# A change to a kernel

A Trainium2 kernel in raw Bass. Each change is traced through the code before it is run; then its result is given, and at the end why.

## The inputs

From the reference program:

~~~python
D_MODEL = 1024
BATCH = 1
SEQ = 512
DEPTH = 1
ATTN_HEADS = 8
ATTN_KV_HEADS = 2
ATTN_HEAD_DIM = 64
Q_PER_KV = ATTN_HEADS // ATTN_KV_HEADS
WINDOW = 128
ATTN_BLOCK = WINDOW
ATTN_WIDTH = ATTN_HEADS * ATTN_HEAD_DIM
KV_WIDTH = ATTN_KV_HEADS * ATTN_HEAD_DIM
HGRN_HEADS = 4
HGRN_KEY_DIM = 128
HGRN_VAL_DIM = 128
HGRN_WIDTH = HGRN_HEADS * HGRN_VAL_DIM
HGRN_KEY_WIDTH = HGRN_HEADS * HGRN_KEY_DIM
HGRN_CHUNK = 32
MIX_WIDTH = ATTN_WIDTH + HGRN_WIDTH
IN_SPLITS = [ATTN_WIDTH, KV_WIDTH, KV_WIDTH, HGRN_KEY_WIDTH, HGRN_KEY_WIDTH, HGRN_WIDTH, HGRN_WIDTH]
IN_WIDTH = sum(IN_SPLITS)
N_GROUPS = 4
EXPERTS_PER_GROUP = 8
N_EXPERTS = N_GROUPS * EXPERTS_PER_GROUP
TOP_K = 2
EXPERT_FF = D_MODEL // 4
NORM_EPS = 1e-6
NEG_INF = -1e30
CTX_LEN = 256
GRID_W = 64
SGU_WIDTH = 1024
SGU_GROUPS = 8
SGU_GROUP_DIM = SGU_WIDTH // SGU_GROUPS
CHUNK = 128
TINY_DIM = 64
ATTN_BLOCK_2 = 128
ROPE_BASE = 10000.0
NA_HEADS = 16
NA_HEAD_DIM = 32
NA_WIDTH = NA_HEADS * NA_HEAD_DIM
def setup_inputs(seed=0):
    out = dict(first_inputs(seed))
    for name, value in second_inputs(seed + 1).items():
        if name != "x":
            out[name + "_2"] = value
    return out
def setup_inputs(seed=0):
    import zlib
    import numpy as np
    out = dict(_drawn_inputs(seed))
    spreads = {}
    factors = {'ln1_pre': 2.955,
     'ln1_post': 3.207,
     'ln2_post': 13.303,
     'attn_out_norm': 3.31,
     'hgrn_lb': 8.0,
     'hgrn_out_norm': 3.701,
     'b_router_group': 8.0,
     'b_router_expert': 3.698,
     'b_in_2': 15.474,
     'sgu_ln_b_2': 82.647,
     'na_rpb_2': 29.793,
     'attn_sinks': 8.0,
     'ctx_2': 25.84,
     'b_ada_2': 3.023,
     'sgu_ln_g_2': 9.554,
     'sgu_b_s_2': 9.303,
     'c_ctx_2': 6.795,
     'tiny_w_o_2': 3.37,
     'b_router_2': 3.001}
    for name, (base, spread) in spreads.items():
        noise = np.random.default_rng([zlib.crc32(name.encode()), seed]).standard_normal(out[name].shape)
        drawn = base * np.exp(spread * noise) if base else spread * noise
        out[name] = __import__('jax').numpy.asarray(drawn.astype(out[name].dtype))
    for name, factor in factors.items():
        out[name] = (out[name] * factor).astype(out[name].dtype)
    return out
~~~

## The kernel

This version passes the check below. Parts that the changes do not touch are left out, as marked.

~~~python
import concourse.bass as bass
from concourse import mybir
from contextlib import ExitStack
F32 = mybir.dt.float32
F32R = mybir.dt.float32r
BF16 = mybir.dt.bfloat16
I32 = mybir.dt.int32
U32 = mybir.dt.uint32
ALU = mybir.AluOpType
ACT = mybir.ActivationFunctionType
AXX = mybir.AxisListType.X
EPS = 1e-6
# ... lines 13 to 24 left out
class Book:
    def __init__(self, make):
        self.make, self.counting, self.sems, self.stages = make, True, {}, []
    def sem(self, name):
        if self.counting:
            return None
        if name not in self.sems:
            self.sems[name] = self.make(name)
        return self.sems[name]
class Stage:
# ... lines 35 to 37 left out
    def up(self, who, *key, by=1):
# ... lines 39 to 43 left out
        return self.book.sem(f"{self.name}_{who}"), by
    def to(self, *key):
# ... lines 46 to 48 left out
        return self.book.sem(f"{self.name}_{who}"), value
class Waits:
    def __init__(self, eng):
        self.eng, self.seen = eng, {}
    def wait_ge(self, sem, value):
        if sem is not None and self.seen.get(id(sem), 0) < value:
            self.eng.wait_ge(sem, value)
            self.seen[id(sem)] = value
# ... lines 57 to 86 left out
def build(nc, a, out):
    ctx = ExitStack()
    with ctx:
# ... lines 90 to 93 left out
        psum = [ctx.enter_context(nc.psum_tensor(f"ps{i}", [128, 512], F32))[:, :] for i in range(8)]
        banks = Ring(book, "bank", psum)
# ... lines 96 to 121 left out
        ident = mem(128)
# ... lines 123 to 207 left out
        def pe_turn(pe, w, st, tag, k, srcs, out, nt=4, order=None):
# ... lines 209 to 211 left out
            for t in range(nt):
                z = pe.transpose(b.ap[:, t * 128:(t + 1) * 128], srcs(t), ident)
            z.then_inc(*st.up("pe", tag, "T", k))
        def sp_weight(sp, w, st, i, src, n, out, order=None):
# ... lines 216 to 279 left out
        def act_first(act, w):
            for i, (dst, src) in enumerate(((vec1, a["vec1"]), (ident, a["ident"]), (vec2, a["vec2"]))):
# ... lines 282 to 307 left out
        def sp_ada(sp, w, n, order=None):
# ... lines 309 to 338 left out
        def pe_ada_fold(pe, w, n, order=None):
# ... lines 340 to 343 left out
            for c in range(4):
                z = pe.transpose(b.ap[:, c * 128:(c + 1) * 128], MS[n % 2][:, c * 128:(c + 1) * 128], ident)
# ... lines 346 to 360 left out
        def dve_diag(dve, w, st, tag, layer, sec, G, need=()):
# ... lines 362 to 365 left out
            for c in range(8):
                col = MOD[:, (sec * 8 + c) * width:(sec * 8 + c) * width + 1]
                dve.tensor_scalar(G[:, c * 128:(c + 1) * 128], ident, col, None, ALU.mult).then_inc(
# ... lines 369 to 842 left out
        def pe_turn1(pe, w, n):
            P = PP[n % 2]
            for hp in range(4):
# ... lines 846 to 849 left out
                for hh in range(2):
                    for part in (0, 1) if n else (1,):
                        z = pe.transpose(b.ap[:, (hh * 2 + part) * 128:(hh * 2 + part + 1) * 128],
                                         P[:, 2 * hp + hh, part * 128:(part + 1) * 128], ident)
# ... lines 854 to 897 left out
        def pe_head(pe, w, h):
# ... lines 899 to 902 left out
            for t in range(4):
                z = pe.transpose(b.ap[:, t * 128:(t + 1) * 128], E3[:, h, t * 128:(t + 1) * 128], ident)
# ... lines 905 to 1036 left out
        def pe_tile_turn(pe, w, st, t, xn, nt=4):
            for half in range(2):
# ... lines 1039 to 1042 left out
                for c in range(4):
                    k = 4 * half + c
                    z = pe.transpose(b.ap[:, c * 128:(c + 1) * 128], xn[:, t, k * 128:(k + 1) * 128], ident)
# ... lines 1046 to 1056 left out
        def pe_tile_major(pe, w, st, t, halves=range(2)):
            for half in halves:
# ... lines 1059 to 1062 left out
                for c in range(4):
                    z = pe.transpose(b.ap[:, c * 128:(c + 1) * 128], ht3[:, 4 * half + c, t * 128:(t + 1) * 128], ident)
# ... lines 1065 to 1182 left out
        def pe_token_major(pe, w, st):
            for t in range(4):
                for half in range(2):
# ... lines 1186 to 1188 left out
                    for c in range(4):
                        z = pe.transpose(b.ap[:, c * 128:(c + 1) * 128], ht3[:, 4 * half + c, t * 128:(t + 1) * 128], ident)
# ... lines 1191 to 1328 left out
        class Experts:
            def __init__(self, tag, E, V, K, S, mask, maskr, weights, H, gu, dn, Y):
# ... lines 1331 to 1347 left out
                if S == E:
                    self.lxg, self.lyb, self.lpb = XG[0:2], YB[2:4], [v[:, 0:512] for v in PBT[0:2]]
                    self.lxb, self.lhb, self.ltb = ([v[:, 0:n] for v in b] for b, n in ((XB, 512), (HB, 128), (TB, 128)))
                else:
                    self.lxg, self.lyb, self.lxb = ([X[:, o + 512 * j:o + 512 * j + 512] for j in range(2)] for o in (0, 1024, 2048))
# ... lines 1353 to 1445 left out
        def pe_loop_tables(pe, w, x):
# ... lines 1447 to 1450 left out
            pe.matmul(b.ap[:, 0:128], bc(x.oe, [128, 128]), ident, start=True, stop=True)
            pe.matmul(b.ap[:, 128:256], bc(x.base, [128, 128]), ident, start=True, stop=True).then_inc(*x.st.up("pe", "tabs"))
# ... lines 1453 to 1498 left out
        def pool_gather(pool, w, x, u):
# ... lines 1500 to 1504 left out
            pool.indirect_dma_start(XG[u % NX], None, x.H, bass.IndirectOffsetOnAxis(ap=GI[:, u:u + 1], axis=0),
                                    bounds_check=1023, oob_is_err=False).then_inc(*x.st.up(f"xg{u % NX}", "xg", u, by=16))
# ... lines 1507 to 1512 left out
        def pe_xrows(pe, w, x, e):
            for v in range(x.V):
# ... lines 1515 to 1518 left out
                w.wait_ge(*x.st.to("xg", u))
                for c in range(4):
                    z = pe.transpose(b.ap[:, c * 128:(c + 1) * 128], XG[u % NX][:, c * 128:(c + 1) * 128], ident)
# ... lines 1522 to 1532 left out
        def sp_expert(sp, w, x, e, parts=range(3)):
# ... lines 1534 to 1592 left out
        def pe_hidden(pe, w, x, e):
# ... lines 1594 to 1597 left out
            for v in range(x.V):
                z = pe.transpose(b.ap[:, v * 128:(v + 1) * 128], HB[e % 2][:, v * 128:(v + 1) * 128], ident)
# ... lines 1600 to 1682 left out
        def act_experts(act, w, x, lo, hi):
            if lo == 0:
                act_xrows(act, w, x, 0)
            for e in range(lo, hi + 1):
                if e < hi:
                    act_gate(act, w, x, e)
                if e < hi and e + 1 < x.E:
                    act_xrows(act, w, x, e + 1)
                if x.V == 1:
                    act_ctx(act, w, e)
        def dve_first_masks(dve, w, x):
            dve_mask(dve, w, x, 0)
            for q in range(NP4):
                if q == 0 and x.V == 1:
                    dve_tokens(dve, w, x, 0, "nt")
                if q + 1 < NP4:
                    dve_mask(dve, w, x, q + 1)
                if q or x.V == 2:
                    dve_tokens(dve, w, x, q, "nt")
        def dve_numbered(dve, w, x):
            dve_counts(dve, w, x)
            dve_ranks(dve, w, x)
            dve_weight_parts(dve, w, x)
        def dve_experts(dve, w, x, L, lo, hi):
            for e in range(lo, hi + 1):
                if e > lo:
                    dve_hidden(dve, w, x, e - 1)
                if e < hi:
                    dve_gate(dve, w, x, e)
                if e == 0:
                    for q in range(NP4):
                        dve_rows(dve, w, x, q)
                    dve_mask(dve, w, x, NP4)
                    if x.V == 2:
                        dve_gate_halves(dve, w, x)
                q = x.pair_at(e) if e < hi else None
                if q is not None:
                    if q + 1 < x.NP:
                        dve_mask(dve, w, x, q + 1)
                    dve_tokens(dve, w, x, q, "nr")
                    dve_rows(dve, w, x, q)
                if e > lo:
                    for v in range(x.V):
                        dve_down(dve, w, x, x.V * (e - 1) + v)
                if x.V == 2 and e in (8, 10, 12, 14):
                    dve_base(dve, w, (e - 8) // 2)
                if e == 1:
                    dve_loop_tables(dve, w, x)
                elif e == 2:
                    dve_loop_tabs(dve, w, x)
                if e == x.F - 3:
                    dve_further_masks(dve, w, x, L)
                if e == x.F - 2:
                    dve_further_tokens(dve, w, x, L)
                if x.V == 1:
                    dve_g2(dve, w, e)
                    dve_ctx(dve, w, e)
        def pool_clear(pool, w, x, need):
            for key in need:
                w.wait_ge(*key)
            pool.memset(XGALL, 0.0).then_inc(*x.st.up("pool", "clear"))
        def pool_experts(pool, w, x, L, lo, hi):
            ahead = NX // x.V
            for u in range(NX if lo == 0 else 0):
                pool_gather(pool, w, x, u)
            for e in range(lo, hi):
                if e + ahead < x.E:
                    for v in range(x.V):
                        pool_gather(pool, w, x, x.V * (e + ahead) + v)
                if e == x.F - 1:
                    pool_further_fetches(pool, w, x, L)
                for v in range(x.V):
                    pool_scatter(pool, w, x, x.V * e + v)
        def sp_experts(sp, w, x, lo, hi):
            for e in range(lo, hi):
                sp_expert(sp, w, x, e)
        class Further:
            def __init__(self, x):
                self.x, self.st = x, stage("f" + x.tag)
            def sem(self, name):
# ... lines 1763 to 1774 stand in the diff
            return i * (2 * KV) + (KV * j + step + 1 + PREV)
        def further_base(dve, x, e, n, at_):
            return dve.tensor_tensor(LTMP[:, 4 * n:4 * n + 4].unsqueeze(2), x.posq[:, :, bass.ds(e, 1)],
                                     bc(at_.unsqueeze(1), [128, 4, 1]), ALU.subtract)
        def further_mask(dve, x, n):
            return dve.tensor_tensor(cut(x.lpb[n], 4), bc(iotaD[:, 0:128].unsqueeze(1), [128, 4, 128]),
                                     bc(LTMP[:, 4 * n:4 * n + 4].unsqueeze(2), [128, 4, 128]), ALU.is_equal)
        def number_at(n):
            return psum[2][:, 8 * n + 16:8 * n + 22]
        def further_number(pe, x, n, e):
            return pe_mm(pe, [(cut(x.lpb[n], 4)[:, t, :], x.RW[:, t, bass.ds(e, 1), :].rearrange("p e j -> p (e j)"))
                              for t in range(4)], number_at(n), check=True)
        def further_place(dve, n):
            return dve.tensor_scalar(LPL[:, n:n + 1], number_at(n)[:, 0:1], HK[:, 0:1], None, ALU.add)
        def further_token(dve, n):
            return dve.tensor_tensor(LIX[n][0], LPL[:, n:n + 1], number_at(n)[:, 1:2], ALU.add)
        def further_start(dve, x, n):
            return dve.tensor_scalar(LIX[n][1], LIX[n][0], float(x.K), x.KH, ALU.mult, ALU.add)
        def further_row(dve, n):
            return dve.tensor_tensor(LROW[:, n:n + 1], LIX[n][1], number_at(n)[:, 2:3], ALU.add)
        def further_up(dve, n):
            return dve.tensor_copy(LIX[n][2], LROW[:, n:n + 1])
        def further_weight(dve, n):
            return dve.tensor_reduce(LIX[n][3], number_at(n)[:, 3:6], AXX, ALU.add)
        def further_result(dve, x, n):
            if x.V == 2:
                return dve.scalar_tensor_tensor(x.lyb[n], psum[6 + n], LIX[n][3], GHV, ALU.mult, ALU.mult)
            return dve.tensor_scalar(x.lyb[n], psum[6 + n], LIX[n][3], None, ALU.mult)
        def further_fetch(pool, x, n):
            return pool.indirect_dma_start(x.lxg[n], None, x.H, bass.IndirectOffsetOnAxis(ap=LIX[n][0], axis=0),
                                           bounds_check=1023, oob_is_err=False)
        def block_expert(eng, x, at_):
            return 0 if book.counting else eng.value_load(x.tab[0:1, at_], min_val=0, max_val=x.E - 1)
        def turns(eng, x):
            return eng.value_load(x.nov[0:1, 0:1], min_val=0, max_val=32)
        def last_user(x, ring_length, n):
            return max(u for u in range(x.V * x.E) if u % ring_length == n)
        def dve_further_masks(dve, w, x, L):
            st = L.st
            w.wait_ge(*x.st.to("tab"))
            w.wait_ge(*x.st.to("tabB"))
            w.wait_ge(*x.st.to("nov"))
            if x.S == x.E:
                w.wait_ge(*x.st.to("nr", x.NP - 1))
            else:
                w.wait_ge(*cb.to("base", 3))
            for n in range(2):
                e = block_expert(dve, x, slice(n, n + 1))
                further_base(dve, x, e, n, x.tabB[:, n:n + 1]).then_inc(*st.up("dve", "base", n))
            for n in range(2):
                w.wait_ge(*st.to("base", n))
                further_mask(dve, x, n).then_inc(*st.up("dve", "P", n))
        def pe_further_numbers(pe, w, x, L):
            st = L.st
            b = banks.turn(st, ("ni",), ("ws",), [2])
            for f in b.free:
                w.wait_ge(*f)
            w.wait_ge(*x.st.to("tab"))
            w.wait_ge(*st.to("P", 1))
            for n in range(2):
                e = block_expert(pe, x, slice(n, n + 1))
                further_number(pe, x, n, e).then_inc(*st.up("pe", "ni", n))
        def dve_further_tokens(dve, w, x, L):
            st = L.st
            w.wait_ge(*st.to("ni", 1))
            for n in range(2):
                further_place(dve, n).then_inc(*st.up("dve", "g0", n))
            for n in range(2):
                w.wait_ge(*st.to("g0", n))
                further_token(dve, n).then_inc(*st.up("dve", "gi", n))
            w.wait_ge(*st.to("gi", 1))
            further_start(dve, x, 0).then_inc(*st.up("dve", "s1"))
            w.wait_ge(*st.to("s1"))
            further_row(dve, 0).then_inc(*st.up("dve", "si"))
            further_weight(dve, 0).then_inc(*st.up("dve", "ws"))
        def pool_further_fetches(pool, w, x, L):
            w.wait_ge(*L.st.to("gi", 1))
            if x.S == x.E:
                for n in range(2):
                    w.wait_ge(*x.st.to("xt", last_user(x, NX, n)))
            else:
                w.wait_ge(*cb.to("base", 3))
            if not book.counting:
                for n in range(2):
                    further_fetch(pool, x, n).then_inc(L.sem(f"xg{n}"), 16)
        def dve_further(dve, w, x, L):
            w.wait_ge(*x.st.to("d", x.S - 1))
            if book.counting:
                return
            n = turns(dve, x)
            sp_, sa, sv = L.sem("pe"), L.sem("act"), L.sem("dve")
            with dve.If(n > 0):
                with dve.Fori(0, n) as i:
                    for j in range(2):
                        m = 1 - j
                        e = block_expert(dve, x, bass.ds(i * 2 + (j + 2), 1))
                        further_base(dve, x, e, j, x.tabB[:, bass.ds(i * 2 + (j + 2), 1)]).then_inc(sv, 1)
                        dve.wait_ge(sv, v_at(i, j, LTM))
                        further_mask(dve, x, j).then_inc(sv, 1)
                        dve.wait_ge(sa, a_at(i, j, LSILU))
                        dve.tensor_tensor(x.lhb[j], x.lhb[j], psum[3 + j][:, 128:256], ALU.mult).then_inc(sv, 1)
                        dve.wait_ge(sp_, p_at(i, j, LHT))
                        dve.tensor_copy(x.ltb[j], psum[5][:, 0:128]).then_inc(sv, 1)
                        further_place(dve, j).then_inc(sv, 1)
                        dve.wait_ge(sv, v_at(i, j, LGP))
                        further_token(dve, j).then_inc(sv, 1)
                        further_start(dve, x, m).then_inc(sv, 1)
                        dve.wait_ge(sv, v_at(i, j, LS1))
                        further_row(dve, m).then_inc(sv, 1)
                        further_weight(dve, m).then_inc(sv, 1)
                        dve.wait_ge(sp_, p_at(i, j, LD))
# ... lines 1886 to 1891 stand in the diff
            w.wait_ge(*x.st.to("h", x.S - 1))
            w.wait_ge(*x.st.to("hte", x.S - 1))
            for u in range(x.V * x.S - 2, x.V * x.S):
                w.wait_ge(*x.st.to("xe", u if x.S == x.E else u + 2))
                w.wait_ge(*x.st.to("y", u))
            if book.counting:
                return
# ... lines 1899 to 1912 stand in the diff
                        pe.wait_ge(L.sem(f"w1{j}"), i * 16 + 16)
                        pe_gate_part(pe, psum[3 + j], x.lxb[j], lambda k: c1[:, k - 4, :], range(4, 8), 0).then_inc(sp_, 1)
# ... lines 1915 to 1920 stand in the diff
                        pe.wait_ge(sv, v_at(i, j, LHTE))
                        pe_down_part(pe, psum[6 + j], x.ltb[j], c2, 0).then_inc(sp_, 1)
        def pe_further_read(pe, x, L):
            if not book.counting:
                pe.wait_ge(L.sem("dve"), turns(pe, x) * (2 * KV) + PREV)
        def act_further(act, w, x, L):
            w.wait_ge(*x.st.to("nov"))
            w.wait_ge(*x.st.to("g", x.S - 1))
            w.wait_ge(*x.st.to("ht", x.S - 1))
            w.wait_ge(*L.st.to("ws"))
            if book.counting:
                return
            n = turns(act, x)
            sp_, sa = L.sem("pe"), L.sem("act")
            with act.If(n > 0):
                with act.Fori(0, n) as i:
                    for j in range(2):
                        act.wait_ge(sp_, p_at(i, j, LXT))
                        act.activation(x.lxb[j], psum[j], ACT.Copy).then_inc(sa, 1)
                        act.wait_ge(sp_, p_at(i, j, LG1))
                        act.activation(x.lhb[j], psum[3 + j][:, 0:128], ACT.Silu).then_inc(sa, 1)
        def pool_further(pool, w, x, L):
            st = L.st
            w.wait_ge(*x.st.to("nov"))
            if x.S == x.E:
                for j in range(2):
                    w.wait_ge(*x.st.to("yo", last_user(x, NY, 2 + j)))
            if not book.counting:
                for j in range(2):
                    pool.indirect_dma_start(x.lyb[j], None, x.H, bass.IndirectOffsetOnAxis(ap=GI[:, 0:1], axis=0),
                                            bounds_check=1023, oob_is_err=False).then_inc(L.sem(f"yo{j}"), 16)
                sp_, sa, sv = L.sem("pe"), L.sem("act"), L.sem("dve")
                n = turns(pool, x)
                with pool.If(n > 0):
                    with pool.Fori(0, n) as i:
                        for j in range(2):
                            pool.wait_ge(sv, v_at(i, j, LGI))
                            pool.sem_inc(L.sem("mark"), 1)
                            further_fetch(pool, x, j).then_inc(L.sem(f"xg{j}"), 16)
                            pool.wait_ge(sv, v_at(i, j, LY))
# ... lines 1961 to 1966 stand in the diff
            if x.S == x.E:
                for u in range(x.V * x.E - NY, x.V * x.E):
                    w.wait_ge(*x.st.to("yo", u))
                w.wait_ge(*x.st.to("xg", x.V * x.E - 1))
            pool.sem_inc(*st.up("pool", "over"))
        def sp_further_load(sp, x, L, fw, q, j, e):
            src = (x.gu[bass.ds(e, 1), 0], x.gu[bass.ds(e, 1), 1], x.dn[bass.ds(e, 1)])[q]
            sp.dma_start(fw[3 * j + q].ap, src.rearrange("a p n -> (a p) n")).then_inc(L.sem(f"w{q}{j}"), 16)
        def sp_further_first(sp, x, L, fw):
            sp.sem_inc(L.sem("pe"), PRE)
            sp.sem_inc(L.sem("dve"), PREV)
            n = turns(sp, x)
            with sp.If(n > 0):
                for j in range(2):
                    e = block_expert(sp, x, slice(j, j + 1))
                    for q in range(3):
                        for f in fw[3 * j + q].free:
                            sp.wait_ge(*f)
                        sp_further_load(sp, x, L, fw, q, j, e)
            return n
        def sp_further_rest(sp, x, L, fw, n):
            with sp.If(n > 1):
                with sp.Fori(0, n - 1) as i:
                    for j in range(2):
                        e = block_expert(sp, x, bass.ds(i * 2 + (j + 2), 1))
                        for q, step in enumerate((LG0, LG1, LD)):
                            sp.wait_ge(L.sem("pe"), p_at(i, j, step))
                            sp_further_load(sp, x, L, fw, q, j, e)
        def sp_further(sp, w, x, L):
            fw = [ring.turn(L.st, ("w", q), ("over",)) for q in range(6)]
            w.wait_ge(*x.st.to("tab"))
            w.wait_ge(*x.st.to("nov"))
            if book.counting:
                return
            n = sp_further_first(sp, x, L, fw)
            sp_further_rest(sp, x, L, fw, n)
            with sp.If(n > 0):
                for q in range(3):
                    for j in range(2):
                        sp.wait_ge(L.sem(f"w{q}{j}"), n * 16)
                        sp.sem_inc(L.sem("mark"), 1)
        def sp_further_among(sp, w, x, L):
            fw = [ring.turn(L.st, ("w", q), ("over",)) for q in range(6)]
            for s in fw:
                ring.until[s.at] = []
            w.wait_ge(*x.st.to("tab"))
            w.wait_ge(*x.st.to("nov"))
            n = 0 if book.counting else sp_further_first(sp, x, L, fw)
            for s in fw:
                for f in s.free:
                    w.wait_ge(*f)
            sp_expert(sp, w, x, x.S)
            sp_expert(sp, w, x, x.S + 1, (0, 1))
            if not book.counting:
                sp_further_rest(sp, x, L, fw, n)
# ... lines 2022 to 2028 stand in the diff
            w.wait_ge(*L.st.to("over"))
            for k in range(x.K // 2):
                done = x.V * (x.E - x.K + 2 * k + 2)
                for u in range(done - NY, done):
                    w.wait_ge(*x.st.to("yo", u))
                for t in range(4):
                    s = ring.turn(st, ("rows", t, k), ("summed", t, k) if k % 2 else ("acc", t, 1 if k == 0 else 5 if t < 2 else 4))
                    for f in s.free:
                        w.wait_ge(*f)
                    sp.dma_start(s.ap, rows[t * 128:(t + 1) * 128, 2048 * k:2048 * k + 2048]).then_inc(*s.up())
        def dve_result_row(dve, w, st, t, r, last):
            s = ring.of(st, "rows", t, r // 2)
            w.wait_ge(*s.landed)
            w.wait_ge(*last)
            dve.tensor_tensor(acc3[:, t, :], acc3[:, t, :], s.ap[:, 1024 * (r % 2):1024 * (r % 2) + 1024], ALU.add).then_inc(
                *st.up("dve", "acc", t, r))
        def dve_result_rows(dve, w, x, st, k):
            for t in range(4):
                for i in range(2 if k == 0 or t < 2 else 1):
                    r = 2 * k + i
                    dve_result_row(dve, w, st, t, r, st.to("acc", t, r - 1 if i else 1) if r else st.to("base", t))
        def pe_results(pe, w, x, st):
            bs = {}
            for t in range(4):
                for half in range(2):
                    b = bs[t, half] = banks.turn(st, ("sum", t, half), ("x", t, half), [2 * t + half])
                    for f in b.free:
                        w.wait_ge(*f)
                s = ring.of(st, "rows", t, 1)
                w.wait_ge(*s.landed)
                for half in range(2):
                    for i in range(2):
                        c = 1024 * i + 512 * half
                        z = pe.matmul(bs[t, half].ap, ident, s.ap[:, c:c + 512], start=i == 0, stop=False)
                z.then_inc(*st.up("pe", "summed", t, 1))
            for t in (2, 3):
                s = ring.of(st, "rows", t, 2)
                w.wait_ge(*s.landed)
                for half in range(2):
                    z = pe.matmul(bs[t, half].ap, ident, s.ap[:, 1024 + 512 * half:1536 + 512 * half], start=False, stop=False)
                z.then_inc(*st.up("pe", "fifth", t))
            for t in range(4):
                s = ring.of(st, "rows", t, 3)
                w.wait_ge(*s.landed)
                for half in range(2):
                    for i in range(2):
                        c = 1024 * i + 512 * half
                        z = pe.matmul(bs[t, half].ap, ident, s.ap[:, c:c + 512], start=False, stop=i == 1)
                    z.then_inc(*st.up("pe", *(("summed", t, 3) if half else ("half", t))))
        xa = Experts("a", 32, 1, 2, 32, m1v, M1, w1v, H1, a["egu1"], a["ed1"], Y1)
        fa = Further(xa)
        ca = stage("ca")
        RES1 = [2, 3, NS + 5, NS + 6]
        CX, HCS = NS + 3, NS + 4
        def sp_more(x, at, until):
            ring.order.insert(at[0], at[1])
            ring.until[at[1]] = until
        CTXJ, CTXS = [13, 14, 4, 11, 12], [4, 5, NS + 7, NS + 8, NS + 7]
        def sp_ctx(sp, w, c):
            i = CTXJ[c]
            s = ring.turn(w2, ("cw", i), ("ctx", i), [CTXS[c]])
            for f in s.free:
                w.wait_ge(*f)
            sp.dma_start(s.ap[:, 0:width2(i)], SRC2[i]).then_inc(*s.up())
        def sp_xa(sp, w):
            for i in (3, 4):
                sp_more(xa, (NS + i - 3, NS + i), [(w1, ("mm", 10, 1))])
            for i in (0, 1, 2):
                sp_more(xa, (NS + i + 2, NS + i), [(n2, ("hrows", 3)), (n2, ("tm", 3, 1)), (xa.st, ("xg", 0))])
            sp_more(xa, (NS + 2, NS + 10), [(n2, ("w", 3))])
            sp_more(xa, (NS + 6, NS + 9), [(n2, ("hrows", 3)), (n2, ("tm", 3, 1)), (xa.st, ("xg", 0))])
            for e in range(xa.E):
                sp_expert(sp, w, xa, e)
                if e == 5:
                    ring.order.remove(CX)
                    ring.order.remove(HCS)
                if e == 8:
                    s = ring.turn(nc_, ("ctx",), ("xn", 1), [CX])
                    for f in s.free:
                        w.wait_ge(*f)
# ... lines 2109 to 2233 left out
        def act_l2(act, w):
# ... lines 2235 to 2270 left out
            act.activation(cut(TWO[64:72, :], 8), bc(ident[64:72, 64:72].unsqueeze(2), [8, 8, 128]), ACT.Copy).then_inc(
# ... lines 2272 to 2491 left out
        def pe_ta_turned(pe, w):
            for q in range(2):
# ... lines 2494 to 2497 left out
                for t in range(4):
                    z = pe.transpose(b.ap[0:64, t * 128:(t + 1) * 128], RO[q][:, t * 64:(t + 1) * 64], ident)
                z.then_inc(*ta.up("pe", "q", q))
        def pe_ta_ready(pe, w, half):
# ... lines 2502 to 2505 left out
            for g in range(4):
                z = pe.transpose(b.ap[:, g * 128:(g + 1) * 128], WSQ[:, 4 * half + g, :], ident)
# ... lines 2508 to 2519 left out
        def pe_ta_turns(pe, w, k):
# ... lines 2521 to 2524 left out
            for c in range(6):
                bb = b1 if c < 4 else b2
                z = pe.transpose(bb.ap[:, c % 4 * 128:(c % 4 + 1) * 128], PBUF[k % 3][:, c * 128:(c + 1) * 128], ident)
# ... lines 2528 to 2536 left out
        def pe_ta_total(pe, w):
# ... lines 2538 to 2541 left out
            for t in range(4):
                z = pe.transpose(b.ap[0:64, t * 128:(t + 1) * 128], TO[:, t * 64:(t + 1) * 64], ident)
# ... lines 2544 to 2851 left out
        def pe_turns(pe, w, n, rs):
            for r in rs:
# ... lines 2854 to 2857 left out
                for k in range(4):
                    z = pe.transpose(b.ap[:, k * 128:(k + 1) * 128], P8[4 * (n % 2) + r][:, k * 128:(k + 1) * 128], ident)
# ... lines 2860 to 2885 left out
        def pe_value_rows(pe, w, gs):
            for g in gs:
# ... lines 2888 to 2891 left out
                for c in range(4):
                    z = pe.transpose(b.ap[:, c * 128:(c + 1) * 128], VT[:, c, 128 * g:128 * g + 128], ident)
# ... lines 2894 to 2922 left out
        def pe_part(pe, w, n):
            b_, j, step = part(n)
            i, js = 15 + b_, slice(j * 128, (j + 1) * 128)
            if step < 2:
                q = step
# ... lines 2928 to 2937 left out
            else:
                half = step - 2
# ... lines 2940 to 2949 left out
        def act_gate_a(act, w, n):
            b_, j, step = part(n)
            i, c = 15 + b_, 2 * b_ + j
            if step == 1:
# ... lines 2954 to 2958 left out
        def act_split(act, w, n):
            b_, j, step = part(n)
            if j and step < 2:
                act_hi(act, w, w2, 16 + b_, step, W2S, 2048)
        def dve_gate_a(dve, w, n):
            b_, j, step = part(n)
            c = 2 * b_ + j
            if step == 3:
# ... lines 2967 to 2970 left out
        def dve_split_rest(dve, w, n):
            b_, j, step = part(n)
            if j and step in (1, 2):
                dve_lo(dve, w, w2, 16 + b_, step - 1, W2S, 2048)
# ... lines 2975 to 3337 left out
        def sp_xb(sp, w):
            sp_more(xb, (3, NS + 10), [(sh, ("d", 3, 1)), (xb.st, ("part", 2)), (xb.st, ("xg", 0))])
            for i, at_ in enumerate((6, 7, 8, NS + 9)):
                sp_more(xb, (i + 3, at_), [(n3, ("hrows", 3)), (n3, ("tm", 3, 1)), (sh, ("gu", 1, 1)), (xb.st, ("xg", 0))])
# ... lines 3342 to 3506 left out
def _lay(i):
# ... lines 3508 to 3530 left out
    o["ident"] = np.eye(128, dtype=f)
# ... lines 3532 to 3617 left out
~~~

## The check

Each version is built for the chip and then run in the instruction-level simulator with its race detector on. The run must end, and the outputs must be finite and agree with the reference within bounds. A version can fail by a data race, a semaphore race, a deadlock, NaN or inf, wrong values, a read of memory that it has not written, or a refusal by the build. The simulator fills memory that was never written with NaN and refuses most reads of bytes that still belong to an earlier tile.

## Change 1, to the kernel above

~~~diff
--- before.py
+++ after.py
@@ -1763,12 +1763,12 @@
                 return book.sem("mark" if name == "mark" else f"l{self.x.tag}_{name}")
             def slots(self):
                 return [ring.of(self.st, "w", q).ap for q in range(6)]
-        KP, KA, KV, PRE, PREV = 6, 2, 11, 13, 1
-        LXT, LG0, LG1, LNI, LHT, LD = range(6)
+        KP, KA, KV, PRE, PREV, AHEAD = 6, 2, 11, 13, 1, 3
+        LG0, LG1, LNI, LXT, LHT, LD = range(6)
         LXE, LSILU = range(2)
         LTM, LP, LH, LHTE, LGP, LGI, LS1, LSI, LWS, LUP, LY = range(11)
         def p_at(i, j, step):
-            return i * (2 * KP) + (KP * j + step + 1 + PRE)
+            return i * (2 * KP) + (KP * j + step + 1 + PRE + AHEAD - (KP if step == LXT else 0))
         def a_at(i, j, step):
             return i * (2 * KA) + (KA * j + step + 1)
         def v_at(i, j, step):
@@ -1886,6 +1886,10 @@
                         dve.wait_ge(L.sem(f"yo{j}"), i * 16 + 16)
                         further_up(dve, j).then_inc(sv, 1)
                         further_result(dve, x, j).then_inc(sv, 1)
+        def further_turn(pe, x, j):
+            for c in range(4):
+                z = pe.transpose(psum[j][:, c * 128:(c + 1) * 128], x.lxg[j][:, c * 128:(c + 1) * 128], ident)
+            return z
         def pe_further(pe, w, x, L):
             w.wait_ge(*x.st.to("nov"))
             w.wait_ge(*L.st.to("ws"))
@@ -1899,14 +1903,12 @@
             n = turns(pe, x)
             sp_, sa, sv = L.sem("pe"), L.sem("act"), L.sem("dve")
             fw = L.slots()
+            pe.wait_ge(L.sem("xg0"), 16)
+            further_turn(pe, x, 0).then_inc(sp_, AHEAD)
             with pe.If(n > 0):
                 with pe.Fori(0, n) as i:
                     for j in range(2):
                         c0, c1, c2 = cut(fw[3 * j], 4), cut(fw[3 * j + 1], 4), cut(fw[3 * j + 2], 2)
-                        pe.wait_ge(L.sem(f"xg{j}"), i * 16 + 16)
-                        for c in range(4):
-                            z = pe.transpose(psum[j][:, c * 128:(c + 1) * 128], x.lxg[j][:, c * 128:(c + 1) * 128], ident)
-                        z.then_inc(sp_, 1)
                         pe.wait_ge(L.sem(f"w0{j}"), i * 16 + 16)
                         pe.wait_ge(sa, a_at(i, j, LXE))
                         pe_gate_part(pe, psum[3 + j], x.lxb[j], lambda k: c0[:, k, :], range(4), 0).then_inc(sp_, 1)
@@ -1915,6 +1917,8 @@
                         e = block_expert(pe, x, bass.ds(i * 2 + (j + 2), 1))
                         pe.wait_ge(sv, v_at(i, j, LP))
                         further_number(pe, x, j, e).then_inc(sp_, 1)
+                        pe.wait_ge(L.sem(f"xg{1 - j}"), i * 16 + 16 * (j + 1))
+                        further_turn(pe, x, 1 - j).then_inc(sp_, 1)
                         pe.wait_ge(sv, v_at(i, j, LH))
                         pe.transpose(psum[5][:, 0:128], x.lhb[j], ident).then_inc(sp_, 1)
                         pe.wait_ge(L.sem(f"w2{j}"), i * 16 + 16)
@@ -1961,6 +1965,8 @@
                             pool.sem_inc(L.sem("mark"), 1)
                             pool.indirect_dma_start(x.Y, bass.IndirectOffsetOnAxis(ap=LIX[j][2], axis=0), x.lyb[j], None,
                                                     bounds_check=1024 * x.K - 1, oob_is_err=False).then_inc(L.sem(f"yo{j}"), 16)
+                pool.wait_ge(sp_, PRE + AHEAD)
+                pool.sem_inc(L.sem("mark"), 1)
                 for name in ("xg0", "xg1", "yo0", "yo1"):
                     pool.wait_ge(L.sem(name), n * 16 + 16)
                     pool.sem_inc(L.sem("mark"), 1)
@@ -2022,7 +2028,7 @@
             parts = [(x.S + 1, 2)] + [(x.S + 2, i) for i in range(3)] + [(x.S + 3, i) for i in range(3)]
             for k, (e, i) in enumerate(parts):
                 if k < 6 and not book.counting:
-                    sp.wait_ge(L.sem("pe"), n * (2 * KP) + (KP * (k // 3) + (LG0, LG1, LD)[k % 3] + 1 + PRE - 2 * KP))
+                    sp.wait_ge(L.sem("pe"), n * (2 * KP) + (KP * (k // 3) + (LG0, LG1, LD)[k % 3] + 1 + PRE + AHEAD - 2 * KP))
                 sp_expert(sp, w, x, e, (i,))
         def sp_results(sp, w, x, L, st):
             rows = x.Y.rearrange("(p k h) d -> p (k h d)", k=x.K, h=2)
~~~

### Trace

1. The diff in order.
 - Constants: `AHEAD = 3` is added, the PE steps are renumbered to LG0=0, LG1=1, LNI=2, LXT=3, LHT=4, LD=5, and `p_at` gains AHEAD and subtracts KP for LXT.
 - `further_turn`: a new helper that makes four transposes of `x.lxg[j]` into `psum[j]`.
 - `pe_further`: a first turn of slot 0 stands before the `If`, with an increment of 3. The turn at the head of each step is gone.
 - Between number and hidden transpose: a wait on `xg{1-j}` and a turn of slot 1-j.
 - `pool_further`: a wait for 16 on the PE semaphore, then a mark.
 - The SP tail waits (k < 6): AHEAD is added.

2. Does each `p_at` name the increment meant? The PE semaphore starts with 13 from SP (`sp.sem_inc(L.sem("pe"), PRE)`) and 3 from the first turn, 16 in all. Step (0,0) then counts LG0 17, LG1 18, LNI 19, turn of slot 1 20, LHT 21, LD 22. Step (0,1) counts 23, 24, 25, turn of slot 0 26, 27, 28.
 - The formula gives LG0(0,0)=0+0+0+1+13+3=17, LHT(0,0)=21, LD(0,1)=28.
 - LXT(0,1)=6+3+1+16-6=20, which is the turn made in (0,0). LXT(1,0)=12+4+16-6=26, made in (0,1).
 - For a middle trip i=5, LXT(5,0)=74, and the turn in (4,1) lifts the count to 16+48+6+4=74.
 All six steps agree.

3. LXT(0,0) is 14, although the first turn adds 3. Can ACT pass early? SP's 13 alone is below 14 and PE's 3 alone is below 14; PE's next increment needs LXE(0,0) from ACT. Hence 14 is crossed only when both have landed, in either order. The old pair was 13 and 1 with the same threshold, so the larger step does not create an alternative way to meet the wait.

4. Is the data in `lxg` there when it is turned? The initial fetches in `pool_further_fetches` give xg0 and xg1 16 each, and the loop's fetch (i,j) adds 16 to xg{j}.
 - The turn before the loop waits xg0 at 16.
 - In (i,0), xg1 is awaited at 16i+16: for i=0 that is the initial fetch.
 - In (i,1), xg0 is awaited at 16i+32: the fetch issued in (i,0).
 - On the last trip i=n-1 the value is 16n+16, exactly the total that Pool's closing wait also uses.
 The Trainium skill's DMA page warns that two DMAs in flight on one semaphore can blur a count. Here the next fetch on xg0 waits LGI(i+1,0), which follows LHT(i+1,0), after PE has passed the earlier wait. One fetch is in flight per semaphore.

5. Can the moved wait lock the loop? In (i,1) PE stands on xg0 before LHT(i,1). That fetch needs LGI(i,0), and DVE reaches `further_place` after LHT(i,0), which PE has already done. Pool issues fetch (i,0) before it waits LY(i,0), and the LY(i-1,1) ahead of it needs LD(i-1,1), also done. DVE's LP for (i,1) is no later obstacle: PE had to see it before its number. For j=0, xg1 at 16i+16 comes from fetch (i-1,1), whose LGI(i-1,1) needs LHT(i-1,1), and Pool's LY(i-1,0) before it needs LD(i-1,0). No cycle.

6. Can a fetch overwrite `lxg` before it is turned? Slot 0 for trip i is turned in (i-1,1), or before the loop. Its overwriting fetch waits LGI(i,0), behind LHT(i,0), and the skill's TensorE page says matmuls complete in program order. Slot 1 is turned in (i,0) and overwritten after LGI(i,1). Closed for both slots.

7. PSUM banks 0 and 1. In (i,0) the turn writes `psum[1]`; its last ACT reader is LXE(i-1,1), which PE awaited by `pe.wait_ge(sa, a_at(i, j, LXE))` before LG0(i-1,1). In (i,1) it writes `psum[0]`, read by LXE(i,0), awaited before LG0(i,0). The first turn, and the slot-1 turn at i=0, come after the prologue's `xe` waits for two units, and the old first turns stood behind those same lines. Other readers inside the loop use banks 2 to 7.

8. ACT now copies into `lxb` earlier. May PE still read it? LXE(i,0) waits the turn in (i-1,1), which completes after LG1(i-1,0), the last reader of `lxb[0]`. LXE(i,1) waits the turn in (i,0), after LG1(i-1,1). ACT's order LXE(i,0), SILU(i,0), LXE(i,1) matches PE's LG1(i,0) before the turn of slot 1. `lhb[j]` keeps its LG1 guard.

9. The leftover turn. In (n-1,1) PE fills `psum[0]` and nobody reads it. Its read of `lxg[0]` ends before LHT(n-1,1), so LGI(n-1,1), Pool's last trip and `over` lie behind it. Later PE writers of bank 0 follow on the same queue.

10. The case n=0. PE now reads `lxg[0]` although no loop runs. Pool waits 16, which needs SP's 13 and the turn, before `over`, so no reuse released by `over` precedes that read. SP sends 13 before its `If`; the turn needs only prologue waits and an initial fetch issued earlier in Pool order. No waiting circle shows.

11. SP's tail with n=0: the six thresholds are 5, 6, 10, 11, 12 and 16. The first five are covered by SP's own 13, and 3 alone meets none. The last, 6+5+1+16-12=16, needs the turn, which the unconditional code supplies. With n=1 the first is 17, LG0(0,0), and the last is 28, LD(0,1). `sp_further_rest` uses `p_at` and follows step 2.

12. Operands and names: `further_turn` uses the old transposes with the same shapes; `sp_` in Pool is defined in that branch; the new PE lines stand after the counting return. Rows that a fetch skips out of bounds keep earlier contents of the buffer, and the unused turn carries them nowhere. Who last wrote `X` for the slots of `xb` lies in lines left out.

13. Weighing: no fault was met. The riskiest new access is the turn of slot 0 in (i,1) against Pool's fetches, closed by the xg0 wait at 16i+32 before it and by LGI(i+1,0) after it. The unconditional read at n=0 is closed by Pool's wait for 16. A pass is forecast, with residual doubt over hidden uses of the PE semaphore.

Verdict before the run: it passes the check (chance of passing: 84 in 100).

### Result

The version passed the check. It also gave the right result on a Trainium2 chip.

## Why change 1 passed

A near version failed with a data race:

~~~text
RaceCondition: Single-core race (core 0)
WRITE(arena_49) without proper synchronization with prior op READ(arena_49) which is PE instruction #2871, but this WRITE is only synchronized with PE instructions through #2870. The current op is SDMA packets on HWDGE queue of Activation (qActDynamicHW) engines 0 (#9 on engine 0).
Prior Instruction I-3565 :  PE Matmult wait:S[la_xg0]>=16 out=[dt.float32@ps0_set:[[512, 128], [1, 128]]] in=[dt.float32@arena_49_set+31232:[[53000, 128], [1, 128]], dt.float32@arena_49_set+43928:[[53000, 128], [1, 128]]] start_tensor_calc=True stop_tensor_calc=True is_transpose=True tile_size=(128, 128) tile_position=(0, 0) 
[cut]
~~~

From that version to this one:

~~~diff
--- before.py
+++ after.py
@@ -1966,4 +1966,6 @@
                             pool.indirect_dma_start(x.Y, bass.IndirectOffsetOnAxis(ap=LIX[j][2], axis=0), x.lyb[j], None,
                                                     bounds_check=1024 * x.K - 1, oob_is_err=False).then_inc(L.sem(f"yo{j}"), 16)
+                pool.wait_ge(sp_, PRE + AHEAD)
+                pool.sem_inc(L.sem("mark"), 1)
                 for name in ("xg0", "xg1", "yo0", "yo1"):
                     pool.wait_ge(L.sem(name), n * 16 + 16)
~~~

The fragile place is the turn that now stands before the `If`: `pe.wait_ge(L.sem("xg0"), 16)` and `further_turn(pe, x, 0)`. It runs for every n, also n = 0, and reads `x.lxg[0]`. With no trip, ACT and DVE never wait for it, and Pool's closing waits on `xg0` to `yo1` count DMAs only, so `st.up("pool", "over")` could be raised while PE still reads. Whatever waits only for `over` could then overwrite the buffer.

The added `pool.wait_ge(sp_, PRE + AHEAD)` keeps it right. Its 16 is SP's 13 plus the turn's 3; neither alone reaches it, and the 3 sits on the last transpose. So `over` follows the turn's reads.

The near version differs only in lacking that wait and the mark. Its message names the read: a PE Matmult with `is_transpose=True`, `wait:S[la_xg0]>=16`, output at `ps0`, which is the first transpose of that turn for `xa`. The writer is a DMA on the Activation queue; its source line is left out, so its path through `over` is likely, not shown.

The deciding rule, from the code and the message: a read that no loop step follows must itself be ordered before the release of its buffer. The version also gave the right result on the chip; the near version there: not run.

The trace in hindsight. Step 10 decided it: Pool's wait for 16 stands before `over`, so "no reuse released by `over` precedes that read". The near run confirms that the order is needed, and the pass settles step 13's doubt about hidden uses of the PE semaphore for the simulated run. Recounted values hold: 16, 17, 20, 26, 28, 74, and the tail's 5, 6, 10, 11, 12, 16. Steps 7 and 9 rested partly on left-out lines, the increments behind the `xe` waits and later users of bank 0. Step 8 leaned on unseen ACT code only for what precedes the loop.

To carry over. When a software-pipelined read is moved ahead of a loop that may run zero times, check that the signal releasing its buffer waits for that read itself, not only for the DMAs that filled it.
